# Schedule and PSUM bank assignment of the two pooling projections inside the attention unit loop, with their semaphore waits

A Trainium2 kernel in raw Bass, reviewed for correctness before it was run.

## The reference

~~~python
import jax, jax.numpy as jnp
from jax import lax
import numpy as np
D_MODEL = 1024
BATCH = 1
SEQ = 512
DEPTH = 2
HEAD_DIM = 64
N_ATTN_HEADS = 8
N_IDX_HEADS = 4
IDX_DIM = 64
TOPK_MAX = 256
POOL_WINDOWS = (2, 4, 8, 16)
N_POOL_GROUPS = 4
POOL_GROUP_DIM = 64
N_MEM_HEADS = 4
N_MEM = 256
D_FF = 2816
Q_BLOCK = 128
EPS = 1e-6
ATTN_W = N_ATTN_HEADS * HEAD_DIM
POOL_W = N_POOL_GROUPS * POOL_GROUP_DIM
MEM_W = N_MEM_HEADS * HEAD_DIM
D_MIX = ATTN_W + POOL_W + MEM_W
IN_SIZES = (ATTN_W, ATTN_W, ATTN_W, N_IDX_HEADS * IDX_DIM, IDX_DIM, N_IDX_HEADS, POOL_W, MEM_W)
IN_OFFSETS = tuple(sum(IN_SIZES[:i + 1]) for i in range(len(IN_SIZES) - 1))
D_IN = sum(IN_SIZES)
kernel_name = "hybrid_dsa_pool_memory_macaron"
def rms_norm(x, g):
    xf = x.astype(jnp.float32)
    y = xf * lax.rsqrt(jnp.mean(xf * xf, axis=-1, keepdims=True) + EPS)
    return (y * g.astype(jnp.float32)).astype(x.dtype)
def swiglu(h, w_gate, w_up, w_down):
    return (jax.nn.silu(h @ w_gate) * (h @ w_up)) @ w_down
def dsa_attention(q, k, v, iq, ik, iw):
    B, S = q.shape[0], q.shape[1]
    n_sel = min(TOPK_MAX, S // 4)
    nb = S // Q_BLOCK
    pos = jnp.arange(S, dtype=jnp.int32)
    def to_blocks(a):
        return jnp.moveaxis(a.reshape((B, nb, Q_BLOCK) + a.shape[2:]), 1, 0)
    def block(args):
        qb, iqb, iwb, tb = args
        dots = jnp.einsum('bqhd,bsd->bqhs', iqb, ik).astype(jnp.float32) * (IDX_DIM ** -0.5)
        score = jnp.einsum('bqhs,bqh->bqs', jax.nn.relu(dots),
                           iwb.astype(jnp.float32) * (N_IDX_HEADS ** -0.5))
        score = jnp.where(pos[None, None, :] <= tb[None, :, None], score, -jnp.inf)
        _, idx = lax.top_k(score, n_sel)
        valid = idx <= tb[None, :, None]
        kg = jax.vmap(lambda kb, ib: kb[ib])(k, idx)
        vg = jax.vmap(lambda vb, ib: vb[ib])(v, idx)
        logits = jnp.einsum('bqhd,bqkhd->bhqk', qb, kg).astype(jnp.float32) * (HEAD_DIM ** -0.5)
        logits = jnp.where(valid[:, None], logits, -jnp.inf)
        p = jax.nn.softmax(logits, axis=-1).astype(vg.dtype)
        return jnp.einsum('bhqk,bqkhd->bqhd', p, vg)
    out = lax.map(block, (to_blocks(q), to_blocks(iq), to_blocks(iw), pos.reshape(nb, Q_BLOCK)))
    return jnp.moveaxis(out, 0, 1).reshape(B, S, -1)
def multiscale_pool(u, w_pool, scale):
    B, S = u.shape[0], u.shape[1]
    uf = u.astype(jnp.float32)
    c = jnp.cumsum(uf, axis=1)
    t1 = jnp.arange(1, S + 1, dtype=jnp.float32)
    means = []
    for g, win in enumerate(POOL_WINDOWS):
        cg = c[:, :, g]
        lagged = jnp.pad(cg, ((0, 0), (win, 0), (0, 0)))[:, :S]
        means.append((cg - lagged) / jnp.minimum(t1, float(win))[None, :, None])
    pooled = (jnp.stack(means, axis=2) - uf).astype(u.dtype)
    y = jnp.einsum('bsgc,gcd->bsgd', pooled, w_pool)
    return y.reshape(B, S, POOL_W) * scale
def memory_attention(mq, mem_n, w_kv, mq_g, mk_g):
    B, M = mem_n.shape[0], mem_n.shape[1]
    mk, mv = jnp.split(mem_n @ w_kv, 2, axis=-1)
    mk = rms_norm(mk.reshape(B, M, N_MEM_HEADS, HEAD_DIM), mk_g)
    mv = mv.reshape(B, M, N_MEM_HEADS, HEAD_DIM)
    mq = rms_norm(mq, mq_g)
    logits = jnp.einsum('bshd,bmhd->bhsm', mq, mk).astype(jnp.float32) * (HEAD_DIM ** -0.5)
    p = jax.nn.softmax(logits, axis=-1).astype(mv.dtype)
    out = jnp.einsum('bhsm,bmhd->bshd', p, mv)
    return out.reshape(out.shape[0], out.shape[1], MEM_W)
def setup_inputs(seed: int = 0) -> dict:
    key = jax.random.key(seed)
    ks = jax.random.split(key, 24)
    f32 = jnp.float32
    def nrm(k, shape, fan_in):
        return jax.random.normal(k, shape, f32) * (fan_in ** -0.5)
    def gain(k, shape):
        return 1.0 + 0.02 * jax.random.normal(k, shape, f32)
    return {
        "x": jax.random.normal(ks[0], (BATCH, SEQ, D_MODEL), f32),
        "mem": jax.random.normal(ks[1], (BATCH, N_MEM, D_MODEL), f32),
        "ffn1_norm": gain(ks[2], (DEPTH, D_MODEL)),
        "ffn1_gate": nrm(ks[3], (DEPTH, D_MODEL, D_FF), D_MODEL),
        "ffn1_up": nrm(ks[4], (DEPTH, D_MODEL, D_FF), D_MODEL),
        "ffn1_down": nrm(ks[5], (DEPTH, D_FF, D_MODEL), D_FF),
        "mix_norm": gain(ks[6], (DEPTH, D_MODEL)),
        "mem_norm": gain(ks[7], (DEPTH, D_MODEL)),
        "w_in": nrm(ks[8], (DEPTH, D_MODEL, D_IN), D_MODEL),
        "q_norm": gain(ks[9], (DEPTH, HEAD_DIM)),
        "k_norm": gain(ks[10], (DEPTH, HEAD_DIM)),
        "w_pool": nrm(ks[11], (DEPTH, N_POOL_GROUPS, POOL_GROUP_DIM, POOL_GROUP_DIM), POOL_GROUP_DIM),
        "pool_scale": gain(ks[12], (DEPTH, POOL_W)),
        "w_mem_kv": nrm(ks[13], (DEPTH, D_MODEL, 2 * MEM_W), D_MODEL),
        "mq_norm": gain(ks[14], (DEPTH, HEAD_DIM)),
        "mk_norm": gain(ks[15], (DEPTH, HEAD_DIM)),
        "w_out": nrm(ks[16], (DEPTH, D_MIX, D_MODEL), D_MIX),
        "ffn2_norm": gain(ks[17], (DEPTH, D_MODEL)),
        "ffn2_gate": nrm(ks[18], (DEPTH, D_MODEL, D_FF), D_MODEL),
        "ffn2_up": nrm(ks[19], (DEPTH, D_MODEL, D_FF), D_MODEL),
        "ffn2_down": nrm(ks[20], (DEPTH, D_FF, D_MODEL), D_FF),
    }
def reference(x, mem, ffn1_norm, ffn1_gate, ffn1_up, ffn1_down, mix_norm, mem_norm, w_in,
              q_norm, k_norm, w_pool, pool_scale, w_mem_kv, mq_norm, mk_norm, w_out,
              ffn2_norm, ffn2_gate, ffn2_up, ffn2_down):
    B, S = x.shape[0], x.shape[1]
    for l in range(DEPTH):
        x = x + 0.5 * swiglu(rms_norm(x, ffn1_norm[l]), ffn1_gate[l], ffn1_up[l], ffn1_down[l])
        h = rms_norm(x, mix_norm[l])
        z = h @ w_in[l]
        aq, ak, av, iq, ik, iw, pu, mq = jnp.split(z, IN_OFFSETS, axis=-1)
        aq = rms_norm(aq.reshape(B, S, N_ATTN_HEADS, HEAD_DIM), q_norm[l])
        ak = rms_norm(ak.reshape(B, S, N_ATTN_HEADS, HEAD_DIM), k_norm[l])
        av = av.reshape(B, S, N_ATTN_HEADS, HEAD_DIM)
        iq = iq.reshape(B, S, N_IDX_HEADS, IDX_DIM)
        y_attn = dsa_attention(aq, ak, av, iq, ik, iw)
        y_pool = multiscale_pool(pu.reshape(B, S, N_POOL_GROUPS, POOL_GROUP_DIM),
                                 w_pool[l], pool_scale[l])
        y_mem = memory_attention(mq.reshape(B, S, N_MEM_HEADS, HEAD_DIM),
                                 rms_norm(mem, mem_norm[l]), w_mem_kv[l],
                                 mq_norm[l], mk_norm[l])
        x = x + jnp.concatenate([y_attn, y_pool, y_mem], axis=-1) @ w_out[l]
        x = x + 0.5 * swiglu(rms_norm(x, ffn2_norm[l]), ffn2_gate[l], ffn2_up[l], ffn2_down[l])
    return x
_drawn_inputs = setup_inputs
def setup_inputs(seed=0):
    import zlib
    import numpy as np
    out = dict(_drawn_inputs(seed))
    spreads = {}
    factors = {'ffn1_norm': 3.304,
     'mix_norm': 2.688,
     'mem_norm': 8.0,
     'q_norm': 8.0,
     'k_norm': 8.0,
     'pool_scale': 4.439,
     'mq_norm': 8.0,
     'mk_norm': 8.0,
     'ffn2_norm': 4.679}
    for name, (base, spread) in spreads.items():
        noise = np.random.default_rng([zlib.crc32(name.encode()), seed]).standard_normal(out[name].shape)
        drawn = base * np.exp(spread * noise) if base else spread * noise
        out[name] = __import__('jax').numpy.asarray(drawn.astype(out[name].dtype))
    for name, factor in factors.items():
        out[name] = (out[name] * factor).astype(out[name].dtype)
    return out
~~~

## The kernel before

This version passed the check below.

Parts that the change does not touch are left out, as marked.

~~~python
import concourse.bass as bass
from concourse import mybir
P = 128
D = 1024
T = 512
LAYERS = 2
HD = 64
HEADS = 8
IDX_HEADS = 4
MEM_HEADS = 4
MEM = 256
FF = 2816
TOPK = min(256, T // 4)
WINDOWS = (2, 4, 8, 16)
EPS = 1e-6
DC = D // P
TT = T // P
MT = MEM // P
FC = FF // P
SLOT = DC * P
RING = 4
MIX_SLOTS = (("iq", 2), ("ik", 1), ("iw", 1), ("av", 4), ("aq", 4), ("ak", 4), ("mq", 2), ("pu", 2),
             ("mk", 2), ("mv", 2), ("out", 8))
FFN_SLOTS = 2 * FC + FC
MIX_BASE = {}
_at = FFN_SLOTS
for _name, _n in MIX_SLOTS:
    MIX_BASE[_name] = _at
    _at += _n
FFN_BASE = (0, _at)
SLOTS = _at + FFN_SLOTS
assert SLOTS % RING == 0
G_FFN1, G_MIX, G_FFN2, G_MEM = 0, DC, 2 * DC, 3 * DC
G_Q, G_K, G_MQ, G_MK, G_POOL = (4 * DC + i for i in range(5))
PARAMS = 4 * DC + 4 + 2
ZT = HEADS // 2 * 2 + MEM_HEADS // 2
NORMED = ZT + MEM_HEADS // 2
Z_ROWS = 2 * ZT
MK_ROW = 32
MK_ROWS = 2 * (NORMED - ZT)
NROW = MK_ROW + MK_ROWS
C_ID = 0
C_ONES = C_ID + P
C_BLOCK = C_ONES + P
C_CAUSAL = C_BLOCK + P
C_SEL = C_CAUSAL + T
C_SEL_MK = C_SEL + ZT * Z_ROWS
C_INV = C_SEL_MK + (NORMED - ZT) * MK_ROWS
C_INVW = C_INV + 2 * 16
C_EPS = C_INVW + 2
CONSTS = C_EPS + 1
X_PARTS = 4
NEG = -1e30
TAKEN = -3e38
ROUNDS = TOPK // 8
FIRST_ROUNDS = ROUNDS - ZT
UNITS_PER_TILE = HEADS + MEM_HEADS
UNITS = TT * UNITS_PER_TILE
POOL_UNITS = (28, 31)
LAG = 3
OUT_ROUND_UNITS = (9, 11, 21, 23)
OUT_ORDER = [4, 5, 0, 1, 2, 3, 6, 7]
FILL = {UNITS - 1: 0, UNITS: 1, UNITS + 1: 4, UNITS + LAG - 1: 2, UNITS + LAG: 3}
ORDER = [0, 1, 2, 3, 4, 5, 6, 7, 8, 9, "mk"]
NORM_ORDER = [0, 4, 1, 5, 2, 6, 3, 7, 8, 9, 10, 11]
NORM_EARLY = 8
POOL_CHAIN = 14
ROUND_CHAIN = 2 * (TT - 1)
DVE_CHAIN = 104
def build(nc, x_t, mem_t, weights, pool_w, params, consts, spreads, out):
    f32, f32r = mybir.dt.float32, mybir.dt.float32r
    ALU, ACT = mybir.AluOpType, mybir.ActivationFunctionType
    ds = bass.ds
    base = -(-nc.sbuf_base // 64) * 64
    tile_b = T * 4
    def place(name, cols, at, dt=f32, parts=P):
        return nc.alloc_sbuf_tensor_at(name, [parts, cols], dt, offset=at)
    cursor = [base]
    def new(name, cols, dt=f32, parts=P):
        at = cursor[0]
        cursor[0] += -(-cols * 4 // 64) * 64
        return place(name, cols, at, dt, parts)
    x = new("x", DC * T)
    h_at = cursor[0]
    h_hi = new("h_hi", DC * T, f32r)
    h_lo = new("h_lo", DC * T, f32r)
    raw = new("raw", RING * SLOT)
    w_hi = new("w_hi", RING * SLOT, f32r)
    w_lo = new("w_lo", RING * SLOT, f32r)
    a_hi_at = cursor[0]
    a_hi = new("a_hi", FC * T, f32r)
    a_lo_at = cursor[0]
    a_lo = new("a_lo", FC * T, f32r)
    r = new("r", T)
    t1 = new("t1", 2 * T)
    t2 = new("t2", 2 * T)
    const = new("const", CONSTS)
    par = new("par", LAYERS * PARAMS)
    wpool = new("wpool", 2 * P)
    cols = new("cols", TT + TT * IDX_HEADS)
    rmem_col = new("rmem_col", MT)
    spread = new("spread", NORMED * P, f32r, NROW)
    assert cursor[0] <= nc.sbuf_usable_end, cursor[0]
    y_hi, y_lo = a_hi, a_lo
    m_hi = a_hi[:, 8 * T:8 * T + DC * MEM]
    m_lo = a_lo[:, 8 * T:8 * T + DC * MEM]
    z = place("z", ZT * T, a_hi_at + 12 * tile_b)
    mem = place("mem", DC * MEM, a_hi_at)
    u = place("u", 2 * T, a_hi_at + 4 * tile_b)
# ... lines 110 to 141 left out
    bank = [nc.alloc_psum_tensor(f"bank{i}", [P, 512], f32) for i in range(8)]
# ... lines 143 to 147 left out
    def sem(name):
        return nc.alloc_semaphore(name)
# ... lines 150 to 208 left out
    ypool_hi = sem("ypool_hi")
    ypool_lo = sem("ypool_lo")
    logit_done = sem("logit_done")
    lm_ready = sem("lm_ready")
# ... lines 213 to 218 left out
    pv_done = sem("pv_done")
    y_ready = sem("y_ready")
    yt_hi = sem("yt_hi")
    yt_lo = sem("yt_lo")
    dve_chain = sem("dve_chain")
    pool_chain = sem("pool_chain")
    ACC = 7
    ACC_BASE = (0, FC * ACC, FC * ACC + 8 * ACC)
    ACC_LAYER = ACC * (2 * FC + 8)
    def unit(n):
        s, h = divmod(n, UNITS_PER_TILE)
        i = TT - 1 - s
        is_mem = h >= HEADS
        return i, (h - HEADS if is_mem else h), is_mem, (MT if is_mem else i + 1)
    def group_end(g):
        s, is_mem = divmod(g, 2)
        return s * UNITS_PER_TILE + (UNITS_PER_TILE if is_mem else HEADS)
    group_after = {group_end(g): g for g in range(2 * TT)}
    def y_bank(g):
# ... lines 238 to 259 left out
    with nc.Block() as block:
# ... lines 261 to 287 left out
        def _(pool):
            G = nc.gpsimd
# ... lines 290 to 345 left out
        def _(pe):
            def mm(out_, lhsT, rhs, start=True, stop=True):
                return nc.tensor.matmul(out_, lhsT, rhs, start=start, stop=stop, skip_group_check=True)
            def passes(out_, w, act, start, stop):
                (whi, wlo), (ahi, alo) = w, act
                mm(out_, whi, ahi, start, False)
                mm(out_, whi, alo, False, False)
                return mm(out_, wlo, ahi, False, stop)
            def weight(pos, at, n=P):
                s = slice(pos * SLOT + at, pos * SLOT + at + n)
# ... lines 356 to 358 left out
            def project_first(l, ph, n):
                for i in range(2):
                    pe.wait_ge(w_ready, l * SLOTS + (n + i + 1))
                    for part in range(2):
                        for k in range(DC):
                            if i == 0 and part == 0:
                                pe.wait_ge(hi_ready, (l * 3 + ph) * DC + (k + 1))
                            mm(bank[i][:, :], weight((n + i) % RING, k * P)[part], chunk(h_hi, k),
                               part == 0 and k == 0, False)
                for i in range(2):
                    for k in range(DC):
                        if i == 0:
                            pe.wait_ge(lo_ready, (l * 3 + ph) * DC + (k + 1))
                        last = mm(bank[i][:, :], weight((n + i) % RING, k * P)[0], chunk(h_lo, k),
                                  False, k == DC - 1)
                    last.then_inc(slot_done, 1)
# ... lines 375 to 380 left out
            def token_sums(l, ph):
                pe.wait_ge(consts_loaded, 16)
                pe.wait_ge(ssq_ready, l * 3 + (ph + 1))
                mm(bank[4][:, :], con(C_ONES, P), chunk(sq, 0)).then_inc(sum_done, 1)
            def accumulate(pos, hi, lo, start, stop, banks=range(DC), at=0):
                for i, j in enumerate(banks):
# ... lines 387 to 429 left out
            def mix(l):
                def at(name, i=0):
                    return MIX_BASE[name] + i
                def heads_sum(j):
                    pe.wait_ge(zsq_ready, l * (ZT + 1) + (j + 1))
                    if ORDER[j] == "mk":
                        for i in range(2):
                            last = mm(bank[6][MK_ROW:NROW, 0:MEM],
                                      con(C_SEL_MK + i * MK_ROWS, MK_ROWS),
                                      t1[:, (j % 2) * T + i * MEM:(j % 2) * T + (i + 1) * MEM],
                                      i == 0, i == 1)
                    else:
                        last = mm(bank[6][0:Z_ROWS, :], con(C_SEL + ORDER[j] * Z_ROWS, Z_ROWS),
                                  chunk(t1, j % 2), j == 0, j == ZT - 1)
                    last.then_inc(zsum_done, 1)
# ... lines 445 to 463 left out
                for i in range(TT):
                    mm(bank[3][:, i:i + 1], r[0:1, i * P:(i + 1) * P], con(C_ONES, 1, 1))
                for i in range(TT):
                    last = mm(bank[3][:, TT + 4 * i:TT + 4 * i + 4], iw[0:4, i * P:(i + 1) * P],
                              con(C_ID, 4, 4))
                last.then_inc(cols_done, 1)
# ... lines 470 to 484 left out
                pe.wait_ge(mssq_ready, l + 1)
                mm(bank[2][:, 0:MEM], con(C_ONES, P), sq[:, 0:MEM]).then_inc(msum_done, 1)
                def project_z(t, name, i):
                    if t < 6:
# ... lines 489 to 505 left out
                for i in range(MT):
                    last = mm(bank[7][:, i:i + 1], rmem[0:1, i * P:(i + 1) * P], con(C_ONES, 1, 1))
                last.then_inc(mcols_done, 1)
                project_z(12, "mq", 0)
# ... lines 510 to 516 left out
                def spread_rms(k):
                    j = NORM_ORDER[k]
                    if k == 0:
                        pe.wait_ge(spread_ready, l + 1)
                        pe.wait_ge(hr_lo_ready, l * 2 + 1)
                    if k < 3:
                        pe.wait_ge(proj_ready, l * 17 + (13 + k))
                    elif k < NORM_EARLY:
                        pe.wait_ge(zn_ready, l * NORMED + (k - 2))
                    elif k == NORM_EARLY:
                        pe.wait_ge(mcols_ready, l + 1)
                    elif k == NORM_EARLY + 1:
                        pe.wait_ge(hrms_ready, (l + 1) * 2)
                    else:
                        pe.wait_ge(zn_ready, l * NORMED + (k - 1))
                    if j == ZT:
                        pe.wait_ge(hr_lo_ready, l * 2 + 2)
                    rows, n = head_rms(j)
                    to = spread_bank(k)[:, 0:n]
                    mm(to, spread[rows, j * P:(j + 1) * P], hr_hi[rows, 0:n], True, False)
                    mm(to, spread[rows, j * P:(j + 1) * P], hr_lo[rows, 0:n], False, True)\
                        .then_inc(spread_done, 1)
                spread_rms(0)
                spread_rms(1)
                pe.wait_ge(m_lo_ready, l + 1)
                project(l, at("mk", 0), bank[4][:, 0:MEM], m_hi, m_lo, MEM)
                spread_rms(2)
                spread_rms(3)
                spread_rms(4)
                project(l, at("mk", 1), bank[4][:, MEM:2 * MEM], m_hi, m_lo, MEM)
                spread_rms(5)
                spread_rms(6)
                pe.wait_ge(w_ready, l * SLOTS + (at("mv") + 2))
                for i in range(MT):
                    for k in range(DC):
                        s, q = divmod(k, 4)
                        last = passes(bank[5][:, i * MEM:(i + 1) * MEM],
                                      pair(m_hi, m_lo, k * MEM + i * P, P),
                                      weight(at("mv", s) % RING, q * MEM, MEM), k == 0, k == DC - 1)
                        if i == MT - 1 and q == 3:
                            last.then_inc(slot_done, 1)
                    if i == 0:
                        spread_rms(7)
                        heads_sum(10)
                pools_after = max(g for n, g in group_after.items() if n + 2 < POOL_UNITS[0])
                def pool_map(i):
                    pe.wait_ge(pool_w_loaded, (l + 1) * 16)
                    pe.wait_ge(pooled_ready, l * 2 + (i + 1))
                    if i == 0:
                        pe.wait_ge(rt_ready, l * 2 * TT + (pools_after + 1))
                    else:
                        pe.wait_ge(ypool_lo, l * 2 + 1)
                    mm(bank[7][:, :], chunk(wpool, i, P),
                       chunk(u, i)).then_inc(pool_done, 1)
                pe.wait_ge(zn_ready, l * NORMED + NORM_EARLY)
                pe.wait_ge(proj_ready, (l + 1) * 17)
                def out_chunk(k, banks=range(DC), done=0):
                    n, c = at("out", k), OUT_ORDER[k]
                    if done < ACC:
                        pe.wait_ge(w_ready, l * SLOTS + (n + 1))
                    accumulate(n % RING, chunk(y_hi, c), chunk(y_lo, c), k == 0, k == DC - 1,
                               banks, done)
                def fill(b):
                    if b == 0:
                        pe.wait_ge(ypool_lo, (l + 1) * 2)
                    if b in (0, 1, 4):
                        pe.wait_ge(lm_ready, l * UNITS + (UNITS - 2 + (0, 1, 4).index(b)))
                    else:
                        pe.wait_ge(pt_ready[b % 2], (l + 1) * (UNITS // 2))
                    at_fill = list(FILL.values()).index(b)
                    out_chunk(0, [b], at_fill)
                    out_chunk(1, [b], at_fill)
                def logits(n):
                    i, h, is_mem, blocks = unit(n)
                    if n >= 3:
                        pe.wait_ge(lm_ready, l * UNITS + (n - 2))
                    p0, j = HD * (h % 2), h // 2
                    qt, kt = (8 + j, 10 + j) if is_mem else (j, 4 + j)
                    if i == TT - 1:
                        pe.wait_ge(zlo_ready, l * NORMED + (NORM_ORDER.index(kt) + 1))
                    q = [t[qt][p0:p0 + HD, i * P:(i + 1) * P] for t in (zn_hi, zn_lo)]
                    k = [t[kt][p0:p0 + HD, 0:blocks * P] for t in (zn_hi, zn_lo)]
                    passes(logit_bank[n % 3][:, 0:blocks * P], q, k, True, True)\
                        .then_inc(logit_done, 1)
                def transpose_p(n):
                    i, h, is_mem, blocks = unit(n)
                    pe.wait_ge(p_ready, l * UNITS + (n + 1))
                    if n >= 2:
                        pe.wait_ge(pt_ready[n % 2], l * (UNITS // 2) + n // 2)
                    for b in range(blocks):
                        last = nc.tensor.transpose(bank[2 + n % 2][:, b * P:(b + 1) * P],
                                                   prob[n % 4][:, b * P:(b + 1) * P], con(C_ID, P))
                    last.then_inc(ptp_done, 1)
                def times_v(n):
                    i, h, is_mem, blocks = unit(n)
                    pe.wait_ge(pt_ready[n % 2], l * (UNITS // 2) + (n // 2 + 1))
                    g = 2 * (TT - 1 - i) + is_mem
                    if h == 0 and g >= 2:
                        pe.wait_ge(y_ready, l * 2 * TT + (g - 1))
                    if n == 0:
                        pe.wait_ge(mv_ready, (l + 1) * MT)
                    if g == 1 and h == 0:
                        pe.wait_ge(zn_ready, (l + 1) * NORMED)
                    p0, j = HD * (h % 2), h // 2
                    for b in range(blocks):
                        val = mv[:, b * MEM + h * HD:b * MEM + (h + 1) * HD] if is_mem else \
                            v[:, b * T + h * HD:b * T + (h + 1) * HD]
                        last = mm(y_bank(g)[p0:p0 + HD, j * P:(j + 1) * P], val,
                                  pt[n % 2][:, b * P:(b + 1) * P], b == 0, b == blocks - 1)
                    last.then_inc(pv_done, 1)
                def spread_sums(g):
                    pe.wait_ge(rinv_ready, l * 2 * TT + (g + 1))
                    if g >= 1:
                        pe.wait_ge(rt_ready, l * 2 * TT + g)
                    if g > pools_after:
                        pe.wait_ge(ypool_lo, (l + 1) * 2)
                    for at_n in range(group_start(g), group_end(g)):
                        j, h = divmod(at_n - group_start(g), 2)
                        last = mm(bank[7][h * HD:(h + 1) * HD, j * P:(j + 1) * P],
                                  rinv[:, at_n:at_n + 1].broadcast_to([P, HD]), con(C_ID, P))
                    last.then_inc(rt_done, 1)
                for n in range(UNITS + LAG + 1):
                    if n in POOL_UNITS:
                        pool_map(POOL_UNITS.index(n))
                    if n < UNITS:
                        logits(n)
                    if NORM_EARLY + n < NORMED:
                        spread_rms(NORM_EARLY + n)
                    if n - 2 in group_after:
                        spread_sums(group_after[n - 2])
                    if 0 <= n - LAG < UNITS:
                        transpose_p(n - LAG)
                    if n in FILL:
                        fill(FILL[n])
                    if 0 <= n - LAG - 1 < UNITS:
                        times_v(n - LAG - 1)
                pe.wait_ge(yt_lo, l * 2 * TT + (2 * TT - 1))
                out_chunk(0, [5], len(FILL))
                out_chunk(1, [5], len(FILL))
                free = list(FILL.values()) + [5]
                out_chunk(2, free)
                pe.wait_ge(yt_lo, (l + 1) * 2 * TT)
                for k in range(3):
                    out_chunk(k, [6, 7], len(free))
                for k in range(3, DC):
                    out_chunk(k)
            pe.sem_inc(slot_done, RING)
            with pe.Fori(0, LAYERS) as l:
                ffn(l, 0)
                mix(l)
                ffn(l, 1)
        @block.scalar
        def _(act):
            def prepare(l, ph, gain, last_slot):
                for j in range(DC):
                    act.wait_ge(x_new, (l * 3 + ph) * DC + (j + 1))
                    nc.scalar.activation(chunk(h_hi, j), chunk(x, j), ACT.Copy,
                                         scale=par[:, ds(l * PARAMS + (gain + j), 1)])\
                        .then_inc(hi_ready, 1)
                if ph == 0:
                    for n in range(2 - RING, -1):
                        round_ahead(l, n)
                round_ahead(l, last_slot)
                for half in range(2):
                    s = slice(half * 4 * T, (half + 1) * 4 * T)
                    nc.scalar.activation(sq[:, s], x[:, s], ACT.Square).then_inc(sq_ready, 1)
# ... lines 683 to 687 left out
            def round_ahead(l, n, off=0):
# ... lines 689 to 691 left out
                act.wait_ge(w_loaded[pos], 16 * (SLOTS // RING) * l + off * (16 // RING)
                            + 16 * ((n + RING) // RING + 1))
                nc.scalar.activation(w_hi[:, s], raw[:, s], ACT.Copy).then_inc(w_hi_done, 1)
            def ffn(l, e):
                at = FFN_BASE[e]
                prepare(l, 2 * e, (G_FFN1, G_FFN2)[e], at - 1)
                root(l, 2 * e)
                with act.Fori(0, FC // 2) as i:
                    f = i * 2
                    for half in range(2):
# ... lines 702 to 708 left out
                        nc.scalar.activation(a_hi[:, ds(f * T + half * T, T)], chunk(t2, half),
                                             ACT.Copy).then_inc(a_hi_ready, 1)
                down = at + 2 * FC
                with act.Fori(0, (FC - 1) // RING) as i:
# ... lines 713 to 717 left out
            def mix(l):
                prepare(l, 1, G_MIX, MIX_BASE["iq"] - 1)
                round_ahead(l, MIX_BASE["iq"])
                act.dma_start(mem[:, :], mem_t[:, :]).then_inc(mem_loaded, 16)
                act.dma_start(wpool[:, :], pool_w[ds(l, 1), :, :].rearrange("a p n -> (a p) n"))\
                    .then_inc(pool_w_loaded, 16)
                act.dma_start(spread_in[:, :], spreads[:, :]).then_inc(spread_loaded, 16)
# ... lines 725 to 727 left out
                for j in range(DC):
                    s = slice(j * MEM, (j + 1) * MEM)
                    nc.scalar.activation(m_hi[:, s], mem[:, s], ACT.Copy,
                                         scale=par[:, ds(l * PARAMS + (G_MEM + j), 1)])\
                        .then_inc(m_hi_ready, 1)
                round_ahead(l, MIX_BASE["ik"])
                nc.scalar.activation(sq[:, 0:DC * MEM], mem[:, :], ACT.Square).then_inc(msq_ready, 1)
                for j in range(3):
                    act.wait_ge(proj_ready, l * 17 + (j + 1))
                    nc.scalar.activation(chunk(idx_hi, j), chunk(idx, j), ACT.Copy)\
                        .then_inc(idx_hi_ready, 1)
                round_ahead(l, MIX_BASE["iw"])
# ... lines 740 to 751 left out
                act.wait_ge(spread_loaded, (l + 1) * 16)
                nc.scalar.activation(spread[:, :], spread_in[:, :], ACT.Copy).then_inc(spread_ready, 1)
                round_ahead(l, MIX_BASE["av"] + 2)
                round_ahead(l, MIX_BASE["av"] + 3)
                act.wait_ge(msum_done, l + 1)
                nc.scalar.activation(rmem[:, :], bank[2][:, 0:MEM], ACT.Sqrt, bias=con(C_EPS),
                                     scale=1.0 / D).then_inc(mrms_ready, 1)
                act.wait_ge(cols_ready, l + 1)
                for i in range(TT):
                    nc.scalar.activation(chunk(v, i), bank[4 + i][:, :], ACT.Copy,
                                         scale=cols[:, i:i + 1]).then_inc(v_ready, 1)
                def squares(j):
                    act.wait_ge(proj_ready, l * 17 + (5 + j if j < ZT else 17))
                    if j >= 2:
                        act.wait_ge(zsum_done, l * (ZT + 1) + (j - 1))
                    src = mk[:, :] if ORDER[j] == "mk" else chunk(z, ORDER[j])
                    nc.scalar.activation(chunk(t1, j % 2), src, ACT.Square).then_inc(zsq_ready, 1)
                def split_hi(k):
                    j = NORM_ORDER[k]
                    act.wait_ge(zn_ready, l * NORMED + (k + 1))
                    t = chunk(z, j) if j < ZT else chunk(mk, j - ZT, MEM)
                    nc.scalar.activation(zn_hi[j], t, ACT.Copy).then_inc(zhi_ready, 1)
                def head_root(stage):
                    rows, n = head_rms(stage * ZT)
                    act.wait_ge(zsum_done, l * (ZT + 1) + (ZT + stage))
                    nc.scalar.activation(hrms[rows, 0:n], bank[6][rows, 0:n], ACT.Sqrt,
                                         bias=const[rows, C_EPS:C_EPS + 1],
                                         scale=1.0 / HD).then_inc(hrms_ready, 1)
                def head_hi(stage):
                    rows, n = head_rms(stage * ZT)
                    act.wait_ge(hinv_ready, l * 2 + (stage + 1))
                    nc.scalar.activation(hr_hi[rows, 0:n], hrms[rows, 0:n], ACT.Copy)\
                        .then_inc(hr_hi_ready, 1)
                for j in range(ZT):
                    round_ahead(l, MIX_BASE["aq"] + j)
                    squares(j)
                round_ahead(l, MIX_BASE["pu"])
                head_root(0)
                head_hi(0)
                round_ahead(l, MIX_BASE["pu"] + 1)
                for k in range(5):
                    split_hi(k)
                squares(ZT)
                for k in range(5, NORM_EARLY):
                    split_hi(k)
                head_root(1)
                act.wait_ge(slot_done, l * SLOTS + (RING + MIX_BASE["mv"] + 2))
                act.wait_ge(mcols_ready, l + 1)
                for i in range(MT):
                    nc.scalar.activation(chunk(mv, i, MEM), chunk(bank[5], i, MEM), ACT.Copy,
                                         scale=rmem_col[:, i:i + 1]).then_inc(mv_ready, 1)
                head_hi(1)
                def pool_hi(i):
                    act.wait_ge(pool_done, l * 2 + (i + 1))
                    nc.scalar.activation(chunk(y_hi, 4 + i), bank[7][:, :], ACT.Copy,
                                         scale=par[:, ds(l * PARAMS + (G_POOL + i), 1)])\
                        .then_inc(ypool_hi, 1)
                def act_copy(to, src):
                    return nc.scalar.activation(to, src, ACT.Copy)
                def exps(n):
                    i, h, is_mem, blocks = unit(n)
                    act.wait_ge(lm_ready, l * UNITS + (n + 1))
                    if n >= 4:
                        act.wait_ge(ptp_done, l * UNITS + (n - 3))
                    nc.scalar.activation(prob[n % 4][:, 0:blocks * P], chunk(t2, n % 2, T, blocks * P),
                                         ACT.Exp, bias=negmax[:, n:n + 1], scale=-1.0,
                                         accum_out=rowsum[:, n:n + 1]).then_inc(p_ready, 1)
                def copy_rt(g):
                    act.wait_ge(rt_done, l * 2 * TT + (g + 1))
                    if g >= 1:
                        act.wait_ge(y_ready, l * 2 * TT + g)
                    c = (group_end(g) - group_start(g)) // 2 * P
                    nc.scalar.activation(rt[:, 0:c], bank[7][:, 0:c], ACT.Copy).then_inc(rt_ready, 1)
                def split_y(g):
                    i, is_mem = query_tile(g), g % 2
                    n = 2 if is_mem else 4
                    y = y_hi[:, (6 if is_mem else 0) * T:(8 if is_mem else 4) * T]
                    act.wait_ge(y_ready, l * 2 * TT + (g + 1))
                    nc.scalar.activation(y.rearrange("p (c t) -> p c t", t=T)[:, :, i * P:(i + 1) * P],
                                         yt[:, 0:n * P].rearrange("p (c t) -> p c t", t=P),
                                         ACT.Copy).then_inc(yt_hi, 1)
                for n in range(UNITS + LAG + 2):
                    if 0 <= n - LAG < UNITS and not on_vector(n - LAG):
                        copy_pt(act, act_copy, l, n - LAG)
                    if n < UNITS:
                        exps(n)
                    if NORM_EARLY + n < NORMED:
                        split_hi(NORM_EARLY + n)
                    if n in OUT_ROUND_UNITS:
                        round_ahead(l, MIX_BASE["out"] - RING + OUT_ROUND_UNITS.index(n))
                    if n - 1 in POOL_UNITS:
                        pool_hi(POOL_UNITS.index(n - 1))
                    if n - 2 in group_after:
                        copy_rt(group_after[n - 2])
                    if n - LAG - 1 in group_after:
                        split_y(group_after[n - LAG - 1])
                for k in range(DC - 1):
                    round_ahead(l, MIX_BASE["out"] + k)
            act.wait_ge(params_loaded, 16)
            round_ahead(0, -RING)
            round_ahead(0, 1 - RING)
            with act.Fori(0, LAYERS) as l:
                ffn(l, 0)
                mix(l)
                ffn(l, 1)
        @block.vector
        def _(dve):
            V = nc.vector
# ... lines 860 to 914 left out
            def mix(l):
# ... lines 916 to 970 left out
                V.reciprocal(rmem[:, :], rmem[:, :]).then_inc(rmem_ready, 1)
                for j in range(ZT):
                    tile = ORDER[j]
                    name, i = ("aq", "ak", "mq")[tile // 4], tile % 4
                    evacuate(4 + j, MIX_BASE[name] + i, chunk(z, tile), bank[tile % 4][:, :],
                             r[:, :])
                    take_largest(l * DVE_CHAIN + links[0])
                    links[0] += ROUND_CHAIN
                dve.wait_ge(mcols_done, l + 1)
                V.tensor_copy(rmem_col[:, :], bank[7][:, 0:MT]).then_inc(mcols_ready, 1)
                evacuate(14, MIX_BASE["pu"], chunk(u, 0), bank[2][:, :], r[:, :])
                def head_inverse(stage):
                    rows, n = head_rms(stage * ZT)
                    dve.wait_ge(hrms_ready, l * 2 + (stage + 1))
                    V.reciprocal(hrms[rows, 0:n], hrms[rows, 0:n]).then_inc(hinv_ready, 1)
                def head_lo(stage):
                    rows, n = head_rms(stage * ZT)
                    dve.wait_ge(hr_hi_ready, l * 2 + (stage + 1))
                    V.tensor_tensor(out=hr_lo[rows, 0:n], in0=hrms[rows, 0:n],
                                    in1=hr_hi[rows, 0:n].bitcast(f32),
                                    op=ALU.subtract).then_inc(hr_lo_ready, 1)
                def normalise(k):
                    j = NORM_ORDER[k]
                    gain = ([G_Q] * 4 + [G_K] * 4 + [G_MQ] * 2 + [G_MK] * 2)[j]
                    dve.wait_ge(spread_done, l * NORMED + (k + 1))
                    t = chunk(z, j) if j < ZT else chunk(mk, j - ZT, MEM)
                    V.scalar_tensor_tensor(out=t, in0=t, scalar=par[:, ds(l * PARAMS + gain, 1)],
                                           in1=spread_bank(k)[:, 0:head_rms(j)[1]], op0=ALU.mult,
                                           op1=ALU.mult).then_inc(zn_ready, 1)
                head_inverse(0)
                dve.wait_ge(dve_chain, l * DVE_CHAIN + links[0])
                V.tensor_scalar(score[:, :], score[:, :], TAKEN, NEG, ALU.not_equal,
                                ALU.mult).then_inc(bias_ready, 1)
                head_lo(0)
                evacuate(15, MIX_BASE["pu"] + 1, chunk(u, 1), bank[3][:, :], r[:, :])
                for k in range(5):
                    normalise(k)
                dve.wait_ge(slot_done, l * SLOTS + (RING + MIX_BASE["mk"] + 2))
                dve.wait_ge(rmem_ready, l + 1)
                for i in range(2):
                    last = V.tensor_tensor(out=chunk(mk, i, MEM), in0=chunk(bank[4], i, MEM),
                                           in1=rmem[:, :], op=ALU.mult)
                last.then_inc(proj_ready, 1)
                for k in range(5, NORM_EARLY):
                    normalise(k)
                head_inverse(1)
                head_lo(1)
                dve.wait_ge(bias_ready, l + 1)
                def pool_lo(i):
                    dve.wait_ge(ypool_hi, l * 2 + (i + 1))
                    V.scalar_tensor_tensor(out=chunk(y_lo, 4 + i), in0=bank[7][:, :],
                                           scalar=par[:, ds(l * PARAMS + (G_POOL + i), 1)],
                                           in1=chunk(y_hi, 4 + i).bitcast(f32), op0=ALU.mult,
                                           op1=ALU.subtract).then_inc(ypool_lo, 1)
                def mask_and_max(n):
                    i, h, is_mem, blocks = unit(n)
                    if is_mem:
                        bias = con(C_CAUSAL, MEM)
                    elif i == 0:
                        bias = con(C_CAUSAL + T - P, P)
                    else:
                        bias = score[:, score_at[i]:score_at[i] + blocks * P]
                    if n >= 2:
                        dve.wait_ge(p_ready, l * UNITS + (n - 1))
                    wait_apart(dve, logit_done, l * UNITS + (n + 1))
                    V.tensor_tensor_reduce(out=chunk(t2, n % 2, T, blocks * P),
                                           in0=logit_bank[n % 3][:, 0:blocks * P], in1=bias,
                                           scale=-HD ** -0.5, scalar=-TAKEN, op0=ALU.add, op1=ALU.min,
                                           accum_out=negmax[:, n:n + 1]).then_inc(lm_ready, 1)
                def invert_sums(g):
                    units = slice(group_start(g), group_end(g))
                    dve.wait_ge(p_ready, l * UNITS + group_end(g))
                    V.reciprocal(rinv[:, units], rowsum[:, units]).then_inc(rinv_ready, 1)
                def over_sums(g):
                    dve.wait_ge(pv_done, l * UNITS + group_end(g))
                    dve.wait_ge(rt_ready, l * 2 * TT + (g + 1))
                    if g >= 1:
                        dve.wait_ge(yt_lo, l * 2 * TT + g)
                    c = (group_end(g) - group_start(g)) // 2 * P
                    V.tensor_tensor(out=yt[:, 0:c], in0=y_bank(g)[:, 0:c], in1=rt[:, 0:c],
                                    op=ALU.mult).then_inc(y_ready, 1)
                def split_y(g):
                    i, is_mem = query_tile(g), g % 2
                    n = 2 if is_mem else 4
                    lo, hi = (t[:, (6 if is_mem else 0) * T:(8 if is_mem else 4) * T]
                              .rearrange("p (c t) -> p c t", t=T)[:, :, i * P:(i + 1) * P]
                              for t in (y_lo, y_hi))
                    dve.wait_ge(yt_hi, l * 2 * TT + (g + 1))
                    V.tensor_tensor(out=lo, in0=yt[:, 0:n * P].rearrange("p (c t) -> p c t", t=P),
                                    in1=hi.bitcast(f32), op=ALU.subtract).then_inc(yt_lo, 1)
                for n in range(UNITS + LAG + 3):
                    if n < UNITS:
                        mask_and_max(n)
                    if 0 <= n - LAG < UNITS and on_vector(n - LAG):
                        copy_pt(dve, V.tensor_copy, l, n - LAG)
                    if n in group_after:
                        invert_sums(group_after[n])
                    if n - LAG - 1 in group_after:
                        over_sums(group_after[n - LAG - 1])
                    if NORM_EARLY + n < NORMED:
                        normalise(NORM_EARLY + n)
                    if n - 1 in POOL_UNITS:
                        pool_lo(POOL_UNITS.index(n - 1))
                    if n - LAG - 2 in group_after:
                        split_y(group_after[n - LAG - 2])
# ... lines 1076 to 1135 left out
def kernel(**inputs):
# ... lines 1137 to 1165 left out
    for name, v in data.items():
        arrays[name] = np.ascontiguousarray(v)
        args.append(nc.dram_tensor(name, arrays[name].shape, mybir.dt.from_np(arrays[name].dtype),
                                   kind="ExternalInput").ap())
    out = nc.dram_tensor("out_t", (P, DC * T), mybir.dt.float32, kind="ExternalOutput").ap()
# ... lines 1171 to 1175 left out
~~~

## The change

The two pooling matmuls used to share bank 7, so the second had to wait until both readers had drained the first. The change gives the second matmul bank 6, which is idle between two memory-attention groups, and issues it one unit earlier, at unit 30. The waits follow the banks: the row-sum spreads on bank 7 need only the first pooling tile drained. The next memory group's value products on bank 6 wait for both tiles.

~~~diff
--- before.py
+++ after.py
@@ -55,9 +55,9 @@
 ROUNDS = TOPK // 8
 FIRST_ROUNDS = ROUNDS - ZT
 UNITS_PER_TILE = HEADS + MEM_HEADS
 UNITS = TT * UNITS_PER_TILE
-POOL_UNITS = (28, 31)
+POOL_UNITS = (28, 30)
 LAG = 3
 OUT_ROUND_UNITS = (9, 11, 21, 23)
 OUT_ORDER = [4, 5, 0, 1, 2, 3, 6, 7]
 FILL = {UNITS - 1: 0, UNITS: 1, UNITS + 1: 4, UNITS + LAG - 1: 2, UNITS + LAG: 3}
@@ -564,10 +564,10 @@
                     pe.wait_ge(pooled_ready, l * 2 + (i + 1))
                     if i == 0:
                         pe.wait_ge(rt_ready, l * 2 * TT + (pools_after + 1))
                     else:
-                        pe.wait_ge(ypool_lo, l * 2 + 1)
-                    mm(bank[7][:, :], chunk(wpool, i, P),
+                        pe.wait_ge(y_ready, l * 2 * TT + (pools_after + 1))
+                    mm(bank[7 - i][:, :], chunk(wpool, i, P),
                        chunk(u, i)).then_inc(pool_done, 1)
                 pe.wait_ge(zn_ready, l * NORMED + NORM_EARLY)
                 pe.wait_ge(proj_ready, (l + 1) * 17)
                 def out_chunk(k, banks=range(DC), done=0):
@@ -612,8 +612,10 @@
                     pe.wait_ge(pt_ready[n % 2], l * (UNITS // 2) + (n // 2 + 1))
                     g = 2 * (TT - 1 - i) + is_mem
                     if h == 0 and g >= 2:
                         pe.wait_ge(y_ready, l * 2 * TT + (g - 1))
+                    if h == 0 and g > pools_after and is_mem:
+                        pe.wait_ge(ypool_lo, (l + 1) * 2)
                     if n == 0:
                         pe.wait_ge(mv_ready, (l + 1) * MT)
                     if g == 1 and h == 0:
                         pe.wait_ge(zn_ready, (l + 1) * NORMED)
@@ -628,9 +630,9 @@
                     pe.wait_ge(rinv_ready, l * 2 * TT + (g + 1))
                     if g >= 1:
                         pe.wait_ge(rt_ready, l * 2 * TT + g)
                     if g > pools_after:
-                        pe.wait_ge(ypool_lo, (l + 1) * 2)
+                        pe.wait_ge(ypool_lo, l * 2 + 1)
                     for at_n in range(group_start(g), group_end(g)):
                         j, h = divmod(at_n - group_start(g), 2)
                         last = mm(bank[7][h * HD:(h + 1) * HD, j * P:(j + 1) * P],
                                   rinv[:, at_n:at_n + 1].broadcast_to([P, HD]), con(C_ID, P))
@@ -802,9 +804,9 @@
                                          scale=rmem_col[:, i:i + 1]).then_inc(mv_ready, 1)
                 head_hi(1)
                 def pool_hi(i):
                     act.wait_ge(pool_done, l * 2 + (i + 1))
-                    nc.scalar.activation(chunk(y_hi, 4 + i), bank[7][:, :], ACT.Copy,
+                    nc.scalar.activation(chunk(y_hi, 4 + i), bank[7 - i][:, :], ACT.Copy,
                                          scale=par[:, ds(l * PARAMS + (G_POOL + i), 1)])\
                         .then_inc(ypool_hi, 1)
                 def act_copy(to, src):
                     return nc.scalar.activation(to, src, ACT.Copy)
@@ -1017,9 +1019,9 @@
                 head_lo(1)
                 dve.wait_ge(bias_ready, l + 1)
                 def pool_lo(i):
                     dve.wait_ge(ypool_hi, l * 2 + (i + 1))
-                    V.scalar_tensor_tensor(out=chunk(y_lo, 4 + i), in0=bank[7][:, :],
+                    V.scalar_tensor_tensor(out=chunk(y_lo, 4 + i), in0=bank[7 - i][:, :],
                                            scalar=par[:, ds(l * PARAMS + (G_POOL + i), 1)],
                                            in1=chunk(y_hi, 4 + i).bitcast(f32), op0=ALU.mult,
                                            op1=ALU.subtract).then_inc(ypool_lo, 1)
                 def mask_and_max(n):
~~~

## The check

The check is the build for the chip, then a run in the instruction-level simulator with its race detector on. The run must end, and the outputs must be finite and agree with the reference within bounds. The ways it can end:

A. it passes
B. a data race: two accesses to the same memory (SBUF, PSUM or DRAM) that nothing orders, a PSUM bank conflict among them
C. a semaphore race: a wait that different increments can meet, or an increment or clear that is not ordered with a wait and can change what the wait sees
D. deadlock or hang: instructions wait on each other for ever, whether the build finds the cycle, the simulator stops, or the run times out
E. NaN or inf turns up in an output or on the way
F. wrong values: finite, but they differ from the reference by more than the check allows
G. a read of memory that was never written or still holds another tile's data, or an access out of bounds
H. the build refuses the kernel: no space, an operand or instruction that the hardware rules do not allow, or a check of the builder such as low-precision accumulation
I. the chip stops the program with an error

## The review, before the run

**Numbers.** `UNITS` is 48. `group_after` is {8:0, 12:1, 20:2, 24:3, 32:4, 36:5, 44:6, 48:7}. `pools_after` takes the last group with n + 2 < 28, so it stays 3.

**Which bank `y_bank` gives (least trust).** Its body is left out. `times_v` waits `y_ready` for group g-2, so the banks alternate with period two. The tail fills bank 5 after `yt_lo` reaches 7 and banks 6 and 7 only after 8, so group 7 cannot be in bank 5. Bank 7 holds the spread sums, so odd (memory) groups use bank 6. The `fill` waits place logits in banks 0, 1, 4 and transposes in 2, 3.

**Bank 6 before the second pool matmul.** Group 3 (units 20–23) is written by `times_v` at trips 24–27 on the same engine. Its only reader is `over_sums(3)` on the vector engine at trip 28. `pe.wait_ge(y_ready, l * 2 * TT + (pools_after + 1))` needs 8l+4, which is exactly that read's increment. Earlier head-sum and spread uses are behind the `zn_ready` wait at g == 1.

**Bank 6 after it.** `pool_hi(1)` reads after `pool_done` 2l+2. `pool_lo(1)` reads after `ypool_hi` 2l+2, so the two readers are not in the bank together. The next writer is group 5, whose first unit is 32, at PE trip 36. There h is 0, g is 5 and `is_mem` is true, so `pe.wait_ge(ypool_lo, (l + 1) * 2)` runs. `unit()` subtracts `HEADS`, so h == 0 does occur in memory groups. Group 4 writes bank 5 and needs no such wait.

**Bank 7.** `pool_map(0)` still waits `rt_ready` 8l+4. Its readers are `pool_hi(0)` and `pool_lo(0)`. The next writer is `spread_sums(4)` at trip 34, which waits `ypool_lo` 2l+1. Vector increments come in order, so the first increment belongs to tile 0, and that read itself followed the scalar read. The weaker wait is enough, since tile 1 is no longer in this bank.

**Accumulation bits.** As the Trainium skill's PSUM page states, a starting matmul clears the written bits over its bank and quadrants. The pool matmul starts and stops in one instruction over the whole bank. Group 3 is finished, and group 5 starts with `b == 0`. No open group loses its bits.

**Deadlock.** PE trip 30 needs only vector trip 28. That trip needs logits 28, transpose 25 and `pv_done` 24, all issued by PE trip 28, plus `rt_ready` from scalar trip 26. Vector trip 29 needs `pool_hi(0)` at scalar trip 29, fed by PE trip 28. Vector trip 31 needs `pool_hi(1)` at scalar trip 31, whose `exps(31)` needs `mask_and_max(31)`, placed earlier in that same vector trip. PE trips 34 and 36 wait on vector trips 29 and 31. There is no cycle.

**Counts.** Per layer, `pool_done`, `ypool_hi` and `ypool_lo` still rise by 2 and `y_ready` by 8. The bases use l consistently. Each has one incrementing engine.

**SBUF aliasing.** `u` lies at `a_hi_at + 4 * tile_b`, so its two chunks are `y_hi` chunks 4 and 5. Each `pool_hi(i)` overwrites its chunk only after the matmul that reads it has raised `pool_done`. `pool_lo(1)` moves from vector trip 32 to 31. If hidden placements put scores under `y_lo`, the group's last mask, unit 31, still precedes it in the same trip, and `pool_lo(1)` waits for `ypool_hi` 2l+2, which the scalar engine raises only after `exps(31)` has waited for that mask's `lm_ready`. `fill(0)` waits for both `ypool_lo` increments before reading chunks 4 and 5.

**Pooling source.** `pooled_ready` 2l+2 is still awaited. The pooling engine's code is unseen, and a dependence on PE trip 30 or later is unlikely.

**Reader consistency.** All three sites use `bank[7 - i]`: the matmul, the scalar copy and the vector subtraction. Shapes, dtypes and arithmetic are unchanged. No GpSimd instruction gains a PSUM operand.

Remaining doubt is confined to the hidden `y_bank`, the placements and the pooling engine.

Chances: A 92%, B 4%, C 0.5%, D 1.5%, E 0.3%, F 1%, G 0.3%, H 0.3%, I 0.1%.

Forecast: A

## The result

The version passed the check.

## An earlier try

An earlier version of this change deadlocked:

~~~text
DeadlockException: Deadlock detected!
simulate(): machine quiescent with 9 timeline(s) still parked — deadlock:
  core 0 I-3053: parked on DeviceAcquire { device: Engine { engine: PE, component: WAIT_STAGE }, role: OTHER, parts: DeviceParts { mask: 65535, mode: 0 } }
  core 0 I-3053: parked on SemWait { wait: SyncWait { sync_type: semaphore, id: 118, ant_name: Some("hi_ready"), wait_mode: sem_ge_reg, wait_value: None, wait_reg: Some("PE_tmp_3050") }, receive_overhead_ns: 29 }
  core 0 I-3055: parked on DeviceAcquire { device: Engine { engine: PE, component: WAIT_STAGE }, role: OTHER, parts: DeviceParts { mask: 65535, mode: 0 } }
  core 0 I-384: parked on SemWait { wait: SyncWait { sync_type: semaphore, id: 104, ant_name: Some("w_hi_done"), wait_mode: sem_ge_reg, wait_value: None, wait_reg: Some("Pool_tmp_381") }, receive_overhead_ns: 35 }
  core 0 I-386: parked on DeviceAcquire { device: Engine { engine: Pool, component: WAIT_STAGE }, role: OTHER, parts: DeviceParts { mask: 65535, mode: 0 } }
[cut]
~~~

From that version to this one:

~~~diff
--- before.py
+++ after.py
@@ -50,23 +50,23 @@
 C_EPS = C_INVW + 2
 CONSTS = C_EPS + 1
 X_PARTS = 4
 NEG = -1e30
 TAKEN = -3e38
 ROUNDS = TOPK // 8
 FIRST_ROUNDS = ROUNDS - ZT
 UNITS_PER_TILE = HEADS + MEM_HEADS
 UNITS = TT * UNITS_PER_TILE
-POOL_UNITS = (28, 31)
-LAG = 2
+POOL_UNITS = (28, 30)
+LAG = 3
 OUT_ROUND_UNITS = (9, 11, 21, 23)
 OUT_ORDER = [4, 5, 0, 1, 2, 3, 6, 7]
-FILL = {UNITS - 1: 0, UNITS: 1, UNITS + 1: 4, UNITS + 2: 2, UNITS + 3: 3}
+FILL = {UNITS - 1: 0, UNITS: 1, UNITS + 1: 4, UNITS + LAG - 1: 2, UNITS + LAG: 3}
 ORDER = [0, 1, 2, 3, 4, 5, 6, 7, 8, 9, "mk"]
 NORM_ORDER = [0, 4, 1, 5, 2, 6, 3, 7, 8, 9, 10, 11]
 NORM_EARLY = 8
 POOL_CHAIN = 14
 ROUND_CHAIN = 2 * (TT - 1)
 DVE_CHAIN = 104
 def build(nc, x_t, mem_t, weights, pool_w, params, consts, spreads, out):
     f32, f32r = mybir.dt.float32, mybir.dt.float32r
     ALU, ACT = mybir.AluOpType, mybir.ActivationFunctionType
@@ -559,20 +559,20 @@
                         spread_rms(7)
                         heads_sum(10)
                 pools_after = max(g for n, g in group_after.items() if n + 2 < POOL_UNITS[0])
                 def pool_map(i):
                     pe.wait_ge(pool_w_loaded, (l + 1) * 16)
                     pe.wait_ge(pooled_ready, l * 2 + (i + 1))
                     if i == 0:
                         pe.wait_ge(rt_ready, l * 2 * TT + (pools_after + 1))
                     else:
-                        pe.wait_ge(ypool_lo, l * 2 + 1)
-                    mm(bank[7][:, :], chunk(wpool, i, P),
+                        pe.wait_ge(y_ready, l * 2 * TT + (pools_after + 1))
+                    mm(bank[7 - i][:, :], chunk(wpool, i, P),
                        chunk(u, i)).then_inc(pool_done, 1)
                 pe.wait_ge(zn_ready, l * NORMED + NORM_EARLY)
                 pe.wait_ge(proj_ready, (l + 1) * 17)
                 def out_chunk(k, banks=range(DC), done=0):
                     n, c = at("out", k), OUT_ORDER[k]
                     if done < ACC:
                         pe.wait_ge(w_ready, l * SLOTS + (n + 1))
                     accumulate(n % RING, chunk(y_hi, c), chunk(y_lo, c), k == 0, k == DC - 1,
                                banks, done)
@@ -607,35 +607,37 @@
                         last = nc.tensor.transpose(bank[2 + n % 2][:, b * P:(b + 1) * P],
                                                    prob[n % 4][:, b * P:(b + 1) * P], con(C_ID, P))
                     last.then_inc(ptp_done, 1)
                 def times_v(n):
                     i, h, is_mem, blocks = unit(n)
                     pe.wait_ge(pt_ready[n % 2], l * (UNITS // 2) + (n // 2 + 1))
                     g = 2 * (TT - 1 - i) + is_mem
                     if h == 0 and g >= 2:
                         pe.wait_ge(y_ready, l * 2 * TT + (g - 1))
+                    if h == 0 and g > pools_after and is_mem:
+                        pe.wait_ge(ypool_lo, (l + 1) * 2)
                     if n == 0:
                         pe.wait_ge(mv_ready, (l + 1) * MT)
                     if g == 1 and h == 0:
                         pe.wait_ge(zn_ready, (l + 1) * NORMED)
                     p0, j = HD * (h % 2), h // 2
                     for b in range(blocks):
                         val = mv[:, b * MEM + h * HD:b * MEM + (h + 1) * HD] if is_mem else \
                             v[:, b * T + h * HD:b * T + (h + 1) * HD]
                         last = mm(y_bank(g)[p0:p0 + HD, j * P:(j + 1) * P], val,
                                   pt[n % 2][:, b * P:(b + 1) * P], b == 0, b == blocks - 1)
                     last.then_inc(pv_done, 1)
                 def spread_sums(g):
                     pe.wait_ge(rinv_ready, l * 2 * TT + (g + 1))
                     if g >= 1:
                         pe.wait_ge(rt_ready, l * 2 * TT + g)
                     if g > pools_after:
-                        pe.wait_ge(ypool_lo, (l + 1) * 2)
+                        pe.wait_ge(ypool_lo, l * 2 + 1)
                     for at_n in range(group_start(g), group_end(g)):
                         j, h = divmod(at_n - group_start(g), 2)
                         last = mm(bank[7][h * HD:(h + 1) * HD, j * P:(j + 1) * P],
                                   rinv[:, at_n:at_n + 1].broadcast_to([P, HD]), con(C_ID, P))
                     last.then_inc(rt_done, 1)
                 for n in range(UNITS + LAG + 1):
                     if n in POOL_UNITS:
                         pool_map(POOL_UNITS.index(n))
                     if n < UNITS:
@@ -797,19 +799,19 @@
                 head_root(1)
                 act.wait_ge(slot_done, l * SLOTS + (RING + MIX_BASE["mv"] + 2))
                 act.wait_ge(mcols_ready, l + 1)
                 for i in range(MT):
                     nc.scalar.activation(chunk(mv, i, MEM), chunk(bank[5], i, MEM), ACT.Copy,
                                          scale=rmem_col[:, i:i + 1]).then_inc(mv_ready, 1)
                 head_hi(1)
                 def pool_hi(i):
                     act.wait_ge(pool_done, l * 2 + (i + 1))
-                    nc.scalar.activation(chunk(y_hi, 4 + i), bank[7][:, :], ACT.Copy,
+                    nc.scalar.activation(chunk(y_hi, 4 + i), bank[7 - i][:, :], ACT.Copy,
                                          scale=par[:, ds(l * PARAMS + (G_POOL + i), 1)])\
                         .then_inc(ypool_hi, 1)
                 def act_copy(to, src):
                     return nc.scalar.activation(to, src, ACT.Copy)
                 def exps(n):
                     i, h, is_mem, blocks = unit(n)
                     act.wait_ge(lm_ready, l * UNITS + (n + 1))
                     if n >= 4:
                         act.wait_ge(ptp_done, l * UNITS + (n - 3))
@@ -1012,19 +1014,19 @@
                                            in1=rmem[:, :], op=ALU.mult)
                 last.then_inc(proj_ready, 1)
                 for k in range(5, NORM_EARLY):
                     normalise(k)
                 head_inverse(1)
                 head_lo(1)
                 dve.wait_ge(bias_ready, l + 1)
                 def pool_lo(i):
                     dve.wait_ge(ypool_hi, l * 2 + (i + 1))
-                    V.scalar_tensor_tensor(out=chunk(y_lo, 4 + i), in0=bank[7][:, :],
+                    V.scalar_tensor_tensor(out=chunk(y_lo, 4 + i), in0=bank[7 - i][:, :],
                                            scalar=par[:, ds(l * PARAMS + (G_POOL + i), 1)],
                                            in1=chunk(y_hi, 4 + i).bitcast(f32), op0=ALU.mult,
                                            op1=ALU.subtract).then_inc(ypool_lo, 1)
                 def mask_and_max(n):
                     i, h, is_mem, blocks = unit(n)
                     if is_mem:
                         bias = con(C_CAUSAL, MEM)
                     elif i == 0:
                         bias = con(C_CAUSAL + T - P, P)
~~~

## Which parts matter

Each of these was run through the same check:

- the change without its part at lines 568 to 569 (from `pe.wait_ge(ypool_lo, l * 2 + 1)`) of the kernel before: gave wrong values ("output 0 (1, 512, 1024): relative error 1.296e+00 (under 2e-2 is asked for); farthest at (0, 220, 167): 71.4230728149414 for -48.38774108886719")
- the change without its part at lines 616 to 616 (from `if n == 0:`) of the kernel before: passed the check
- the change without its part at lines 632 to 632 (from `pe.wait_ge(ypool_lo, (l + 1) * 2)`) of the kernel before: passed the check

## Why

**Bank 6 before the second pooling matmul.** The new `mm(bank[7 - i][:, :], chunk(wpool, i, P),` writes bank 6 at PE trip 30. Group 3 holds units 20 to 23, so `times_v` writes it at PE trips 24 to 27. Its reader `over_sums(3)` runs at vector trip 28 (24 + `LAG` + 1). The wait `pe.wait_ge(y_ready, l * 2 * TT + (pools_after + 1))` asks for 8l+4, which that read raises.

No other printed wait reaches so far. By trip 29, `times_v` at unit 24 has waited only for `y_ready` 8l+3. `pt_ready` for unit 25 reaches at most `copy_pt` in vector trip 28, which stands before `over_sums` there. By the printed waits, a count one lower would therefore let the matmul overwrite products still being read. That slip was not run.

**Matmul and readers must name one bank.** The run without the part at lines 568 to 569 put back both the old wait and `bank[7]`. The scalar and vector readers still used `bank[7 - i]`. They read bank 6, where the second pooling tile had never been put, and the check failed with relative error 1.296. That run shows that the matmul cannot stay on the old bank when its two readers move. It says nothing about the `y_ready` wait alone, because both lines left together.

**Bank 6 afterwards.** Group 5 starts at unit 32, which is PE trip 36. The added `ypool_lo` wait in `times_v` orders it, yet the run without that wait passed. Printed code explains this. `pool_lo(1)` runs in vector trip 31, and `mask_and_max(32)` follows it on the same engine. At PE trip 35, `logits` waits `pe.wait_ge(lm_ready, l * UNITS + (n - 2))`, which is unit 32's increment. The PE is thus already behind the last read of bank 6.

**Bank 7 afterwards.** `spread_sums(4)` runs at PE trip 34. The run that kept the stronger `(l + 1) * 2` passed, so the relaxation is not needed for correctness. The call already waits for `rinv_ready` 8l+5, raised by `invert_sums(4)` in vector trip 32, after `pool_lo(1)`. In the kernel before, `pool_lo(1)` came later within vector trip 32, after `invert_sums(4)`, so the wait for 2l+2 did real work there. Moving the unit from 31 to 30 made it spare. Dropping both `ypool_lo` waits at once was not run.

**The earlier deadlock is not about the pooling banks.** The two diffs together show that the earlier try differs from the passing kernel before only in `LAG = 2` and in how `FILL` is spelled. Its last `FILL` key was `UNITS+3`, which is 51, while `range(UNITS + LAG + 1)` ended at trip 50. `fill(3)` was never issued, yet `free = list(FILL.values()) + [5]` still counted bank 3 as filled.

In code order, the PE's missing fill and the output tail come before `ffn(l, 1)`. The PE was parked on `hi_ready`, which the printed PE code awaits in `project_first`. The scalar engine raises `hi_ready` in `prepare`, only after `act.wait_ge(x_new, ...)`. Its `round_ahead` calls there, which raise `w_hi_done`, come after all eight of those waits, and the Pool engine was parked on `w_hi_done`. This fits a scalar engine that waits for output tiles. With `LAG` 3, key 51 lies inside `range(52)`, and the keys now follow `LAG`.

**Not settled.** The trace is cut, the phase of the parked wait is not shown, and neither is the code that raises `x_new`. `LAG = 2` with corrected keys was not run. The body of `y_bank` is left out, so group 3 and group 5 in bank 6 is a deduction that the pass supports.

## On a chip

The pass leaves open how the chip's own timing treats these bank handovers. The PSUM page of the Trainium skill says that two engines on one bank and quadrant at once raise an error and can return wrong data, so a run there rests on the semaphores attached to the matmul, the scalar copy and the vector instructions in the code. No chip run is shown.

## The review in hindsight

The forecast was right. The deciding step was matching `y_ready` 8l+4 to `over_sums(3)` in vector trip 28, together with the finding that all three sites use `bank[7 - i]`. The run with lines 568 to 569 put back confirms the second point: mixed banks give wrong values.

One slip is small: "PE trip 30 needs only vector trip 28" holds for the pooling matmul, while `times_v` at unit 26, later in that PE trip, waits for the `pt_ready` that belongs to `copy_pt` in trip 29. No cycle follows from it. Another point was right but left incomplete. For group 5 the review wrote that "`pe.wait_ge(ypool_lo, (l + 1) * 2)` runs" and let the ordering rest on it. The run without that wait passed. `logits` at PE trip 35 already waits for `lm_ready` from `mask_and_max(32)`, which follows `pool_lo(1)` on the vector engine.

The same gap shows for bank 7. "The weaker wait is enough" is true, but `rinv_ready` 8l+5 already covers both pooling reads, so the choice of count there decides nothing. Comparing vector trips 31 and 32 with the PE's waits at trips 34 and 35 would have shown both.

## What to carry to other kernels

When a result moves to another PSUM bank, change the writer and every reader together: here a matmul left on the old bank gave finite wrong values, with no race or deadlock reported. For each wait that is added or relaxed, look for a wait the engine has already passed that implies it; here a run showed the added bank 6 wait spare, and the code suggests the same for the bank 7 wait. Such an implied order belongs to one schedule: with the second pooling matmul at unit 31, the bank 7 wait did real work. When a pipeline lag changes, check that every trip number in a schedule table still lies inside the loop's range.
